# A change to a kernel

A Trainium2 kernel in Tile. Each change is traced through the code before it is run; then its result is given, and at the end why.

## The inputs

From the reference program:

~~~python
D_MODEL = 2048
BATCH = 1
SEQ = 256
DEPTH = 2
GRID_W = 64
CTX_LEN = 256
HEAD_DIM = 128
N_GROUPS = 4
GROUP_HEADS = D_MODEL // (N_GROUPS * HEAD_DIM)
GROUP_WIDTH = GROUP_HEADS * HEAD_DIM
MIX_WIDTH = N_GROUPS * GROUP_WIDTH
KV_HEADS = 2
KV_WIDTH = KV_HEADS * HEAD_DIM
DIFF_DIM = HEAD_DIM // 2
WINDOW = 128
Q_BLOCK = 128
NA_WIN_H = 8
NA_WIN_W = 16
NA_COL_BLOCK = 16
NA_KEY_COLS = NA_COL_BLOCK + NA_WIN_W
ROPE_THETA = 10000.0
EPS = 1e-6
NEG_INF = -1e30
IN_SIZES = (GROUP_WIDTH, GROUP_WIDTH, GROUP_WIDTH,
            GROUP_WIDTH, KV_WIDTH, KV_WIDTH,
            GROUP_WIDTH, GROUP_WIDTH, GROUP_WIDTH,
            GROUP_WIDTH, KV_WIDTH, KV_WIDTH,
            MIX_WIDTH)
IN_WIDTH = sum(IN_SIZES)
DEPTH_2 = 1
CHUNK = 64
N_META = 16
D_SSM = D_MODEL // 2
SSM_GROUP = 16
N_SSM_GROUPS = D_SSM // SSM_GROUP
SSM_STATE = 64
DT_MIN = 1e-3
DT_MAX = 1e-1
MLA_HEADS = 8
QK_NOPE = 128
QK_ROPE = 64
V_HEAD = 128
Q_LORA = 512
KV_LORA = 256
ROPE_BASE = 10000.0
def setup_inputs(seed=0):
    out = dict(first_inputs(seed))
    for name, value in second_inputs(seed + 1).items():
        if name != "x":
            out[name + "_2"] = value
    return out
def setup_inputs(seed=0):
    import zlib
    import numpy as np
    out = dict(_drawn_inputs(seed))
    spreads = {}
    factors = {'win_sink': 8.0,
     'qk_q_norm_g': 8.0,
     'qk_k_norm_g': 6.682,
     'lam_re_2': 162.552,
     'lam_im_2': 23.048,
     'log_dt_2': 21.616,
     'b_re_2': 8.0,
     'b_im_2': 8.0,
     'c_re_2': 8.0,
     'c_im_2': 8.0}
    for name, (base, spread) in spreads.items():
        noise = np.random.default_rng([zlib.crc32(name.encode()), seed]).standard_normal(out[name].shape)
        drawn = base * np.exp(spread * noise) if base else spread * noise
        out[name] = __import__('jax').numpy.asarray(drawn.astype(out[name].dtype))
    for name, factor in factors.items():
        out[name] = (out[name] * factor).astype(out[name].dtype)
    return out
~~~

## The kernel

This version passes the check below. Parts that the changes do not touch are left out, as marked.

~~~python
import math
from collections import deque
from contextlib import ExitStack
import numpy as np
import concourse.bass as bass
import concourse.tile as tile
from concourse import mybir
from concourse._compat import with_exitstack
F32 = mybir.dt.float32
F32R = mybir.dt.float32r
I32 = mybir.dt.int32
AF = mybir.ActivationFunctionType
ALU = mybir.AluOpType
AX = mybir.AxisListType
ADD, SUB, MUL, MAX = ALU.add, ALU.subtract, ALU.mult, ALU.max
D = 2048
# ... lines 17 to 20 left out
LAT, CTX = 2, 258
# ... lines 22 to 65 left out
NT = 272
# ... lines 67 to 197 left out
def program(ctx: ExitStack, tc: tile.TileContext, A, stop=None):
    nc = tc.nc
    V, S, P, T, SY = nc.vector, nc.scalar, nc.gpsimd, nc.tensor, nc.sync
    ctx.enter_context(tc.manual_schedule())
    const = ctx.enter_context(tc.tile_pool(name="const", bufs=1))
    wp = ctx.enter_context(tc.tile_pool(name="wp", bufs=2))
# ... lines 204 to 206 left out
    def cst(name, shape, src=None, eng=None):
# ... lines 208 to 214 left out
    class Stream:
        RB, HB = 5, 5
# ... lines 217 to 219 left out
        def add(self, key, name, u0, n, size=512):
            for u in range(n):
                self.seq.append((key, name, u0 * 65536 + u * 128 * size, size))
# ... lines 223 to 231 left out
                t = wp.tile([128, 512], F32, tag="raw", name="raw", bufs=self.RB)
# ... lines 233 to 244 left out
        def low_to(self, n):
            self.high_to(n)
            while self.low_n < min(n, len(self.seq)):
# ... lines 248 to 250 left out
                lo = wp.tile([128, 512], F32R, tag="wl", name="wl", bufs=self.HB)
# ... lines 252 to 254 left out
        def take(self, key, n, width, more=True):
# ... lines 256 to 259 left out
            for _ in range(n):
# ... lines 261 to 264 left out
                h, lo = self.hl.pop(j)
# ... lines 266 to 271 left out
    def products(ps, w, act_, ranges, k0, nk, chunk, shared=False):
# ... lines 273 to 278 left out
    def products_v(ps, w, act_, ranges, k0, nk, chunk, shared=False):
# ... lines 280 to 291 left out
    class Pipe:
        def __init__(self):
            self.wait, self.act, self.go = deque(), [], True
        def add(self, g):
            self.wait.append(g)
# ... lines 297 to 307 left out
        def post(self):
# ... lines 309 to 317 left out
    pipe, vp = Pipe(), Pipe()
# ... lines 319 to 323 left out
    later = {"pre": [], "post": []}
    def run_later(w):
        todo, later[w] = later[w], []
# ... lines 327 to 333 left out
    def post():
        run_later("post")
        pipe.post()
        if beside["vp"]:
            vp.post()
    def idle():
        evacs()
        pre()
        post()
    def drain(*pipes):
        evacs()
        while any(p.busy() for p in pipes) or later["pre"] or later["post"]:
# ... lines 346 to 352 left out
    def mm3(out, wh, wl, ah, al, start, stop):
        T.matmul(out, wh, ah, start=start, stop=False)
        T.matmul(out, wh, al, start=False, stop=False)
        T.matmul(out, wl, ah, start=False, stop=stop)
    def split(h, lo, src):
        S.copy(out=h, in_=src)
        V.tensor_tensor(out=lo, in0=src, in1=h.bitcast(F32), op=SUB)
    def gsplit(h, lo, src, g):
        S.activation(out=h, in_=src, func=AF.Copy, scale=g)
        V.scalar_tensor_tensor(out=lo, in0=src, scalar=g, in1=h.bitcast(F32), op0=MUL, op1=SUB)
# ... lines 363 to 368 left out
    def pair(key, rg, evac, before=None, prods=products):
        ps, shared = banks(rg, prods)
        for k0 in range(0, KC, 4):
# ... lines 372 to 378 left out
            post()
        pend.append(lambda: evac(ps))
    def trio(keys, rg, evac, before, prods):
        ps = [banks(rg, p)[0] for p in prods]
        for k0 in range(0, KC, 4):
            evacs()
            before(k0)
            for key, p, f in zip(keys, ps, prods):
# ... lines 387 to 390 left out
                post()
        for p, e in zip(ps, evac):
            pend.append(lambda p=p, e=e: e(p))
    ident = cst("ident", [128, 128], "ident")
    ones = const.tile([128, 1], F32, name="ones")
    V.memset(ones, 1.0)
# ... lines 397 to 413 left out
    acc272 = const.tile([128, NT], F32, name="acc272")
# ... lines 415 to 419 left out
    def small(name, n, bufs=6):
        return sm.tile([128, n], F32, tag=name, name=name, bufs=bufs)
    def colsum(pst, i, sq, w=128):
        T.matmul(pst[:w, i:i + 1], sq, ones[:, 0:1], start=True, stop=True)
    def rstd_of(pst, n, dim, name, bufs=2):
        v = small(name + "v", n, 1)
        V.tensor_scalar(v, pst[:, :n], 1.0 / dim, EPS, op0=MUL, op1=ADD)
# ... lines 427 to 433 stand in the diff
            tiles.append((t, w))
# ... lines 435 to 441 stand in the diff
            idx = [i for i, x in enumerate(tiles) if x[1] == w]
            c = slice(idx[0], idx[-1] + 1)
            V.tensor_scalar(v[:w, c], pst[:w, c], 1.0 / dim, EPS, op0=MUL, op1=ADD)
            P.tensor_tensor(out=r[:w, c], in0=v[:w, c], in1=mhalf[:w, c], op=ALU.pow)
        yield
        psb = ps_(tag)
        for i, (t, w) in enumerate(tiles):
            T.matmul(psb[:, t:t + w], r[:w, i:i + 1].to_broadcast([w, 128]), ident[:w, :w], start=True, stop=True)
        yield
        S.copy(out=out, in_=psb[:, :n])
    def run_now(g):
        for _ in g:
            pass
    def bcast(psb, r, n):
        for i in range(n):
            T.matmul(psb[:, i * 128:(i + 1) * 128], r[:, i:i + 1].to_broadcast([128, 128]), ident, start=True, stop=True)
    act = b1.enter_context(tc.tile_pool(name="act", bufs=1))
    aw = b1.enter_context(tc.tile_pool(name="aw", bufs=2))
    nH = act.tile([128, 16, 512], F32R, name="nH")
    nL = act.tile([128, 16, 512], F32R, name="nL")
    N_ = (nH, nL)
    rope = act.tile([128, 4, 256], F32, name="rope")
    S.dma_start(out=rope, in_=A["rope"])
    win = act.tile([128, 2, 128], F32, name="win")
    S.dma_start(out=win, in_=A["win"])
    nam = act.tile([128, 256], F32, name="nam")
    S.dma_start(out=nam, in_=A["na"])
    def t2k(name="t2"):
        return aw.tile([128, 512], F32, tag="t2", name=name, bufs=3)
    def p2k(name="P"):
        return aw.tile([128, 512], F32, tag="P", name=name, bufs=3)
    FULL, LATC, CTXC = (0, 512), (0, 256), (256, 512)
    DUO, TRIO = ORDER[0][:2], ORDER[1][:3]
    for l in range(2):
        for part in ("c", "")[1 - l:]:
            for j in range(4):
                for i in (DUO, TRIO)[l]:
                    W.add((l, *part) + WIN[i][0], f"win{l}", 8 * i + 2 * j, 2)
        for i in ORDER[l][3 if l else 2:]:
            W.add((l,) + WIN[i][0], f"win{l}", 8 * i, 8)
        for m in range(8 if l else 5):
            W.add((l, "o", m), f"wout{l}", 8 * m, 8)
        if l == 0:
            for c in "cl":
                for m in range(5, 8):
                    W.add((0, "o" + c, m), "wout0", 8 * m, 8)
    for p in (0, 1, 4, 5, 6, 7, 2, 3):
        W.add(("in2", p), "win2", 8 * p, 4 if p == 7 else 8)
    for p in range(6):
        W.add(("qb", p), "wqb", 2 * p, 2)
    for p in range(4):
        W.add(("kvb", p), "wkvb", 2 * p, 2)
    for p in range(8):
        W.add(("ob", p), "wob", 4 * p, 4)
    for p in range(4):
        W.add(("glu", p), "wglu", 4 * p, 4)
    for p in range(8):
        W.add(("oa", p), "woa", 4 * p, 4)
    for part, (a, b) in enumerate(((0, FA), (FA, 43))):
        for m in range(a, b):
            W.add(("up", m), "wup", 8 * m, 8)
# ... lines 503 to 506 left out
    th = t2k("th")[:, :32]
# ... lines 508 to 510 left out
    S.activation(out=thv, in_=cT, func=AF.Tanh, scale=0.5)
    V.scalar_tensor_tensor(out=cs, in0=thv, scalar=1.0, in1=cT, op0=ADD, op1=MUL)
    V.tensor_scalar(cs, cs, 0.5, None, op0=MUL)
    def mod_acc(acc, v, k, w, first):
        if first:
            V.tensor_scalar(acc, w, cs[:, k, v:v + 1], None, op0=MUL)
        else:
            V.scalar_tensor_tensor(out=acc, in0=w, scalar=cs[:, k, v:v + 1], in1=acc, op0=MUL, op1=ADD)
# ... lines 519 to 527 left out
    slot = slots()
# ... lines 529 to 540 left out
    def mod_first(q, steps):
        raw = mod_load(q)
        ps = ps_("S")
        acc = aw.tile([128, 2, 512], F32, tag=("pth", "ptl")[q // 4], name="acc", bufs=1)
        acc = [acc[:, v, :] for v in range(2)]
# ... lines 546 to 562 left out
        S.copy(out=row, in_=ps[:2, :])
        def finish():
            pt = ps_("X")
# ... lines 566 to 573 left out
    def mod_later(l, q, vs):
# ... lines 575 to 580 left out
        acc = {v: aw.tile([128, 512], F32, tag=f"acc{v}", name="acc", bufs=1) for v in vs}
        for k in range(16):
            w = raws.pop(k)
            for v in vs:
                mod_acc(acc[v], v, k, w, k == 0)
# ... lines 586 to 590 left out
        two = len(vs) == 2
        w, x = 512 if two else 256, acc[vs[-1]]
        t = t2k("fold")
        S.copy(out=t[64:, :w], in_=x[:64, 512 - w:])
        if two:
            S.copy(out=x[:64], in_=acc[0][64:])
            P.tensor_tensor(out=x[:64], in0=x[:64], in1=acc[0][:64], op=ADD)
            P.tensor_tensor(out=x[64:], in0=x[64:], in1=t[64:], op=ADD)
        else:
            S.copy(out=t[:64, :w], in_=x[64:, :w])
            P.tensor_tensor(out=x[:64, :w], in0=x[:64, :w], in1=t[:64, :w], op=ADD)
            P.tensor_tensor(out=x[64:, :w], in0=x[64:, w:], in1=t[64:, :w], op=ADD)
# ... lines 603 to 605 left out
        yield from hold()
        n = w // 128
        pt = ps_("X")
        for j in range(n):
            T.matmul(pt[:, 2 * j:2 * j + 2], x[:, j * 128:(j + 1) * 128], half, start=True, stop=True)
        yield "go"
        o = mod[l][:, :, 4 * q:4 * q + 4] if two else mod[l][:, 0, 4 * q:4 * q + 4].rearrange("p (v j) -> p v j", v=2)
        b = bmod[:, l, 4 * q:4 * q + 4]
        b = b.unsqueeze(1).to_broadcast([128, 2, 4]) if two else b.rearrange("p (v j) -> p v j", v=2)
        V.tensor_tensor(out=o, in0=pt[:, :2 * n].rearrange("p (j v) -> p v j", v=2), in1=b, op=ADD)
# ... lines 616 to 618 left out
        V.scalar_tensor_tensor(out=gsc[:, vs, k0:k1], in0=mod[l][:, vs, 16 + k0:16 + k1], scalar=1.0,
                               in1=preg[:, l, k0:k1].unsqueeze(1).to_broadcast([128, vs.stop - vs.start, k1 - k0]), op0=ADD, op1=MUL)
    def norm_in(k):
        t = t2k("nrm")
        for v, c in enumerate((LATC, CTXC)):
            S.activation(out=t[:, c[0]:c[1]], in_=hb[:, k, 2 + c[0]:2 + c[1]], func=AF.Identity,
                         scale=gsc[:, v, k:k + 1], bias=mod[0][:, v, k:k + 1])
        split(nH[:, k, :], nL[:, k, :], t)
    duo_ps = [[ps_(t) for t in tags] for tags in (("mm", "mm"), ("mm", "PT"))]
    def times_rb(j, eng):
        for k in range(4 * j, 4 * j + 4):
            eng.tensor_tensor(out=hb[:, k, 2:514], in0=hb[:, k, 2:514], in1=rb, op=MUL)
    def prod_of(i):
        return products_v if WIN[i][0][0] == "v" else products
    def first_steps(j):
        ws = []
        for i in DUO:
            ws.append(W.take((0,) + WIN[i][0], 2, 256, False))
# ... lines 637 to 640 left out
        if j < 3:
            times_rb(j + 1, P)
# ... lines 643 to 655 left out
    xacc, xacc2 = p2k("xacc"), p2k("xacc2")
    for k in range(16):
        xs = hb[:, k, 2:514]
        if k < 2:
            S.activation(out=(xacc, xacc2)[k], in_=xs, func=AF.Square)
        else:
            sq = t2k("sq")
            S.activation(out=sq, in_=xs, func=AF.Square)
            if k % 3 == 1:
# ... lines 665 to 673 stand in the diff
        mod_first(5 + j, steps)
        mod_first(1 + j, steps)
        run_now(steps)
        W.load_to(4 * j + 8)
    fins.pop(0)()
    run_now(first_steps(3))
    def dump_split(h, lo, dst):
        o = t2k("dbg")
        V.tensor_tensor(out=o[:, :h.shape[1]], in0=h.bitcast(F32), in1=lo.bitcast(F32), op=ADD)
        SY.dma_start(out=dst, in_=o[:, :h.shape[1]])
# ... lines 684 to 692 left out
    S.dma_start(out=lamt, in_=A["lam"])
    V.tensor_tensor(out=pr, in0=lamt[:, :, 0::2, :], in1=lamt[:, :, 1::2, :], op=MUL)
    sm4 = small("lam4", 4, 1)
    sm4v = sm4.rearrange("p (l i) -> p l i", i=2)
    V.tensor_reduce(out=sm4v, in_=pr, axis=AX.X, op=ADD)
    S.activation(out=sm4, in_=sm4, func=AF.Exp)
    for l in range(2):
        li = 0.8 - 0.6 * math.exp(-0.3 * l)
        V.tensor_tensor(out=lamc[:, l, 0:1], in0=sm4v[:, l, 1:2], in1=sm4v[:, l, 0:1], op=SUB)
        V.tensor_scalar(lamc[:, l, 0:1], lamc[:, l, 0:1], li, None, op0=SUB)
        V.tensor_scalar(lamc[:, l, 1:2], subg[:, l:l + 1], 0.5 * (1.0 - li), None, op0=MUL)
    def horner(q, x, cs_, first):
        V.tensor_scalar(q, x, first, None, op0=MUL)
# ... lines 706 to 708 left out
    def s5_tables():
# ... lines 710 to 717 left out
        def vexp(x, ex, em, k, r, q, e2):
            V.tensor_scalar(x, x, -87.0, 88.0, op0=MAX, op1=ALU.min)
            V.tensor_scalar(k, x, 1.4426950408889634, MAGIC, op0=MUL, op1=ADD)
            V.tensor_scalar(k, k, MAGIC, None, op0=SUB)
# ... lines 722 to 738 left out
        yield from vexp(ldt, dt, None, t[1], t[2], t[3], t[4])
# ... lines 740 to 742 left out
        V.tensor_tensor(out=x, in0=re, in1=dt, op=MUL)
        V.tensor_tensor(out=th_, in0=im, in1=dt, op=MUL)
        yield from vexp(x, s5r, em, t[4], t[5], t[6], t[7])
# ... lines 746 to 749 left out
        V.tensor_scalar(k, k, MAGIC, None, op0=SUB)
        V.scalar_tensor_tensor(out=a, in0=k, scalar=-6.28125, in1=th_, op0=MUL, op1=ADD)
        V.scalar_tensor_tensor(out=a, in0=k, scalar=-2029 / 1048576, in1=a, op0=MUL, op1=ADD)
        V.scalar_tensor_tensor(out=a, in0=k, scalar=-(2 * math.pi - 6.28125 - 2029 / 1048576), in1=a, op0=MUL, op1=ADD)
        yield
        yield
        V.tensor_scalar(a, a, 0.5, None, op0=MUL)
        V.tensor_tensor(out=x2, in0=a, in1=a, op=MUL)
        f_ = math.factorial
        horner(q, x2, [-1 / f_(11), 1 / f_(9), -1 / f_(7), 1 / f_(5), -1 / f_(3)], 1 / f_(13))
        V.scalar_tensor_tensor(out=sn, in0=q, scalar=1.0, in1=a, op0=ADD, op1=MUL)
# ... lines 761 to 763 left out
        V.tensor_scalar(c1, q, 1.0, None, op0=ADD)
        co0, si0 = pw[:, 0, 0, :], pw[:, 0, 1, :]
        V.scalar_tensor_tensor(out=com, in0=sn, scalar=-2.0, in1=sn, op0=MUL, op1=MUL)
        V.tensor_scalar(co0, com, 1.0, None, op0=ADD)
        V.scalar_tensor_tensor(out=si0, in0=sn, scalar=2.0, in1=c1, op0=MUL, op1=MUL)
# ... lines 769 to 771 left out
        V.tensor_tensor(out=nre, in0=em, in1=co0, op=MUL)
        V.tensor_tensor(out=nre, in0=nre, in1=com, op=ADD)
        V.tensor_tensor(out=nim, in0=s5r, in1=si0, op=MUL)
        V.tensor_tensor(out=inv, in0=re, in1=re, op=MUL)
        V.tensor_tensor(out=u, in0=im, in1=im, op=MUL)
        V.tensor_tensor(out=inv, in0=inv, in1=u, op=ADD)
# ... lines 778 to 780 left out
        for v, (p0, q0, op) in enumerate(((nre, nim, ADD), (nim, nre, SUB))):
# ... lines 782 to 787 left out
        for i in range(2):
# ... lines 789 to 795 left out
            for v, op in enumerate((SUB, ADD)):
                tab = t2k("tb").rearrange("p (a n c) -> p a n c", a=2, c=16)
# ... lines 798 to 800 left out
                o = t2k("bo").rearrange("p (n g c) -> p n g c", g=2, c=16)
                for g_ in range(2):
                    S.activation(out=o[:, :, g_, :], in_=tab[:, 0], func=AF.Copy, scale=half[:, g_:g_ + 1])
                P.dma_start(out=btab[v, :, n0:n0 + 16, :].rearrange("p n c -> p (n c)"), in_=o.rearrange("p n g c -> p (n g c)"))
        yield
        yield
        for j in range(8):
# ... lines 808 to 813 left out
            V.tensor_tensor(out=pw[:, j + 1, 0, :], in0=pw[:, j + 1, 0, :], in1=u, op=SUB)
# ... lines 815 to 817 left out
        for n in range(32):
            e = aw.tile([128, 2, NT], F32, tag="mraw", name="et", bufs=2)
            if n % 8 == 0:
                V.memset(e0[:, :, 0, 0:1], 1.0)
                V.memset(e0[:, :, 1, 0:1], 0.0)
                for lev in range(5):
# ... lines 824 to 826 left out
                    tab = t2k("ea").rearrange("p (v n t) -> p v n t", v=2, n=8)
# ... lines 828 to 835 left out
                    V.tensor_tensor(out=er, in0=er, in1=ta, op=SUB)
                    V.tensor_tensor(out=ei, in0=ei, in1=tb, op=ADD)
            S.copy(out=e[:, :, 0:32], in_=e0[:, n % 8])
            for lev in range(5, 9):
# ... lines 840 to 842 left out
                if lev < 8:
                    tab = t2k("eb").rearrange("p (v t) -> p v t", v=2)
# ... lines 845 to 851 left out
                V.scalar_tensor_tensor(out=er, in0=e[:, 0, :w], scalar=c, in1=ta, op0=MUL, op1=SUB)
                V.scalar_tensor_tensor(out=ei, in0=e[:, 0, :w], scalar=s_, in1=tb, op0=MUL, op1=ADD)
            P.dma_start(out=etab[n], in_=e)
    have, done_o = {}, {}
# ... lines 856 to 859 left out
    def finish_o(l, m, n, src):
        o = O_at(l, m, 0, n)
        if have.get((l, m)):
            V.scalar_tensor_tensor(out=o, in0=src[:, :n], scalar=0.5, in1=o, op0=MUL, op1=MUL)
        else:
            S.activation(out=o, in_=src[:, :n], func=AF.Copy, scale=0.5)
            have[l, m] = "o"
        done_o[l, m] = done_o.get((l, m), 0) + 1
    def evac_gate(l, m0, pss, n):
        o = [O_at(l, m0 + i, 0, n) for i in range(2)]
# ... lines 870 to 885 stand in the diff
            S.copy(out=dst[b + half:b + 2 * half], in_=src[b:b + half])
    def roped(srcs, which, dsts):
        ts = [aw.tile([128, 256], F32, tag="qr", name="qr", bufs=2) for _ in srcs]
        for t, src in zip(ts, srcs):
            swap_halves(t, src, (64, 32)[which])
        for dst, src in zip(dsts, srcs):
            V.tensor_tensor(out=dst, in0=src, in1=rope[:, 2 * which, :], op=MUL)
        for t in ts:
            P.tensor_tensor(out=t, in0=t, in1=rope[:, 2 * which + 1, :], op=MUL)
        def add():
            for t, dst in zip(ts, dsts):
                V.tensor_tensor(out=dst, in0=dst, in1=t, op=ADD)
        return add
    def split2(hs, los, srcs):
        for h, src in zip(hs, srcs):
            S.copy(out=h, in_=src)
        for h, lo, src in zip(hs, los, srcs):
            V.tensor_tensor(out=lo, in0=src, in1=h.bitcast(F32), op=SUB)
    qk, rq_of = {}, {}
    def kept(n, pss):
        while left["kp"]:
            idle()
        left["kp"] = len(pss)
        out = []
        for ps in pss:
            t = aw.tile([128, 512], F32, tag="kp", name="kp", bufs=2)
            S.copy(out=t[:, :n], in_=ps[:, :n])
            out.append(t[:, :n])
        return out
    def evac_qk(l, what, grp, i, ps2, c0, n, new=True):
# ... lines 916 to 919 left out
        h, lo = qk[what]
        nl = 256 - c0 if c0 < 256 else 0
        def heads():
            for j in range(2 if what == "q" else 0):
                hh = 2 * i + j
                kh = j if grp in "AN" else i
                vb = {"A": hh, "N": hh, "B": i, "D": 2 + i}[grp]
                left["S"] += 1
                left["PV"] += 1
                pipe.add(head(l, grp, hh, j, kh, vb, l == 0))
        if grp == "D":
            pipe.add(dnorm(l, what, i, kept(n, ps2), n, h, lo))
            heads()
            return
        src, add = [ps[:, :n] for ps in ps2], lambda: None
        if grp != "N" and nl:
            t = [t2k("qf") for m in range(2)]
            if n > nl:
                for m in range(2):
                    S.copy(out=t[m][:, nl:n], in_=src[m][:, nl:n])
            add = roped([x[:, :nl] for x in src], 1 if grp == "A" else 0, [x[:, :nl] for x in t])
            src = [x[:, :n] for x in t]
        hs, los = ([x[:, m, c0:c0 + n] for m in range(2)] for x in (h, lo))
        def high():
            add()
            for o, x in zip(hs, src):
                S.copy(out=o, in_=x)
            later["pre"].append(low)
        def low():
            for o, x, y in zip(los, src, hs):
                V.tensor_tensor(out=o, in0=x, in1=y.bitcast(F32), op=SUB)
            heads()
        later["post"].append(high)
    def sqa(src, n):
        t = aw.tile([128, 512], F32, tag="sqa", name="sqa", bufs=1)
        S.activation(out=t[:, :n], in_=src, func=AF.Square)
        return t
    def dnorm(l, what, i, raw, n, h, lo):
        yield from hold()
        yield
        nt = n // 128
        pst = ps_("X")
        for m in range(2):
            sq = sqa(raw[m], n)
            yield
            for j in range(nt):
                colsum(pst, nt * m + j, sq[:, j * 128:(j + 1) * 128])
            yield
        r = rstd_of(pst, 2 * nt, 128, "rd" + what)
# ... lines 969 to 983 left out
        add = roped(turned, 0, turned)
        yield
        add()
        split2([h[:, m, :n] for m in range(2)], [lo[:, m, :n] for m in range(2)], raw)
# ... lines 988 to 990 left out
    def evac_v(i, ps2, c0, n, new=True):
# ... lines 992 to 995 left out
        hs, los, srcs = [], [], []
        for b in range(n // 256):
            c = slice(c0 + 256 * b, c0 + 256 * b + 256)
            h, lo = (t[:, 2 * i:2 * i + 2, c].rearrange("p m (t d) -> p t m d", d=128) for t in vv["v"])
            hs.append(h)
            los.append(lo)
            srcs.append(ps2[b].rearrange("p (t m d) -> p t m d", m=2, d=128))
        split2(hs, los, srcs)
    def s_max(ps, scale, scol=None, m=None, sinkc=None):
# ... lines 1005 to 1016 left out
    def s_exp(ps, scale, out, nm, scol=None, sinkc=None):
        s = small("s", 1, 8)
        S.activation(out=out, in_=ps, func=AF.Exp, bias=nm, scale=scale if scol is None else scol, accum_out=s)
# ... lines 1020 to 1022 left out
        S.activation(out=e, in_=sinkc, func=AF.Exp, bias=nm, scale=1.0)
# ... lines 1024 to 1030 left out
    def head(l, grp, hh, qi, kh, vb, with_ctx):
        (qH, qL), (kH, kL) = qk["q"], qk["k"]
        m = HEAD0[grp] + hh
        subs = 2 if grp == "A" else 1
        scale = DIFF_SCALE if grp == "A" else HD_SCALE
        sk = sink[:, l, hh:hh + 1] if grp == "B" else None
        nb = []
        def scores(ps, sub, qa, ka, kb):
            pa, pb = (64 * sub, 64 * sub + 64) if grp == "A" else (0, 128)
            mm3(ps, qH[pa:pb, qi, qa:qa + 128], qL[pa:pb, qi, qa:qa + 128],
                kH[pa:pb, kh, ka:kb], kL[pa:pb, kh, ka:kb], True, True)
        def lat_scores(qt):
            if grp == "N" and qt == 0:
                t = p2k("nab").rearrange("p (a b) -> p a b", a=2)
                SY.dma_start(out=t, in_=A["nab"][l, hh])
                nb.append(t)
            out = []
            for s_ in range(subs):
                ps = ps_("S")
                scores(ps, s_, qt * 128, 0, 512)
                out.append(ps)
# ... lines 1052 to 1058 left out
        def soft(pss, qts, n):
            if nb and len(nb) == 1:
                V.scalar_tensor_tensor(out=nb[0], in0=nb[0], scalar=1.0 / HD_SCALE,
                                       in1=nam.unsqueeze(1).to_broadcast([128, 2, 256]), op0=MUL, op1=ADD)
                nb.append(True)
            out, nms, sums = [None] * subs, {}, {}
            for i in reversed(range(subs)):
                out[i] = p2k()
                for c, qt in enumerate(qts):
                    p = pss[i][:, c * n:c * n + n]
                    scol = rq_of[hh][:, qt:qt + 1] if grp == "D" else None
                    mx = None
                    if n == 512 and grp == "N":
# ... lines 1072 to 1076 left out
                    if n == 512 and grp == "B":
# ... lines 1078 to 1080 left out
            for i in reversed(range(subs)):
                for c, qt in enumerate(qts):
                    scol = rq_of[hh][:, qt:qt + 1] if grp == "D" else None
                    sums[i, c] = s_exp(pss[i][:, c * n:c * n + n], scale, out[i][:, c * n:c * n + n], nms[i, c], scol, sk)
            return out, sums, n, len(qts)
        def norm(x):
            out, sums, n, cnt = x
            for c in range(cnt):
                o = [t[:, c * n:c * n + n] for t in out]
                rs = [s_inv(*sums[i, c]) for i in range(subs)]
                if grp == "A":
# ... lines 1092 to 1097 left out
            return out[0]
        def lat_t(p):
            pt = ps_("PT")
            for j in range(4):
                T.transpose(pt[:, j * 128:(j + 1) * 128], p[:, j * 128:(j + 1) * 128], ident)
            return pt
        pth = []
        def lat_e(qt, pt):
# ... lines 1106 to 1112 stand in the diff
                mm3(po[:, a:a + 256], vH[:, vb, 128 * kt:128 * kt + 128], vL[:, vb, 128 * kt:128 * kt + 128],
                    pth[0][:, i, :], pth[1][:, i, :], i == 0, i == len(kts) - 1)
        s0 = lat_scores(0)
        yield
        x0 = soft(s0, (0,), 512)
        yield
        s1 = lat_scores(1)
        if not with_ctx:
            left["S"] -= 1
        yield
        p0 = norm(x0)
        x1 = soft(s1, (1,), 512)
        yield
        pt0 = lat_t(p0)
        if with_ctx:
# ... lines 1128 to 1143 stand in the diff
        n = 256
        if with_ctx:
            n = 512
            pt = ps_("PT")
            for qt in range(2):
                for kt in range(2):
                    T.transpose(pt[:, kt * 256 + qt * 128:kt * 256 + qt * 128 + 128],
                                pc[:, qt * 256 + kt * 128:qt * 256 + kt * 128 + 128], ident)
            yield
            pth[:] = [aw.tile([128, 4, 256], F32R, tag=t, name=t, bufs=1) for t in ("pth", "ptl")]
            split(pth[0][:, :2, :], pth[1][:, :2, :], pt.rearrange("p (k q) -> p k q", q=256))
# ... lines 1155 to 1158 left out
        if grp != "A":
# ... lines 1160 to 1162 left out
        sq = sqa(po[:, :n], n)
        if have.get((l, m)):
            V.scalar_tensor_tensor(out=o, in0=po[:, :n], scalar=lamc[:, l, 1:2], in1=o, op0=MUL, op1=MUL)
        else:
            S.activation(out=o, in_=po[:, :n], func=AF.Copy, scale=lamc[:, l, 1:2])
            have[l, m] = "o"
        yield
        yield from hold()
        pst = ps_("X")
        for j in range(n // 128):
            colsum(pst, j, sq[:, j * 128:(j + 1) * 128])
        yield
        r = rstd_of(pst, n // 128, 128, "rs")
# ... lines 1176 to 1179 left out
        V.tensor_tensor(out=o, in0=psb[:, :n], in1=o, op=MUL)
        done_o[l, m] = done_o.get((l, m), 0) + 1
# ... lines 1182 to 1186 left out
        if key[0] == "g":
            return lambda ps: evac_gate(l, 2 * key[1], ps, n)
        return lambda ps: evac_qk(l, key[0], key[1], key[2], ps, rg[0], n, new)
    def layer_in(l):
        for i in ORDER[l][3 if l else 2:]:
            key = WIN[i][0]
            rg = FULL if l == 0 or key[0] in "kv" else LATC
            pair((l,) + key, rg, in_evac(l, key, rg), prods=prod_of(i))
# ... lines 1195 to 1200 stand in the diff
            n = rg[1] - rg[0]
            acc = accs[l]() if m2 == 0 else acc_of[0]
            acc_of[0] = acc
            for m in range(2):
                k = 2 * m2 + m
                S.copy(out=O_at(l, k, rg[0], rg[1]), in_=ps[m][:, :n])
# ... lines 1207 to 1216 stand in the diff
            ks = range(k0, k0 + 4)
            while any(done_o.get((l, k)) != 2 for k in ks):
                idle()
            split2([nH[:, k, :n] for k in ks], [nL[:, k, :n] for k in ks], [O_at(l, k, 0, n) for k in ks])
        return f
    def trans(v, zacc, done):
        c0 = 256 * v
        sl = slice(c0, c0 + 256)
        xs = {}
        def load(j):
            t = aw.tile([128, 4, 256], F32, tag=("pth", "ptl")[j % 2], name="xs", bufs=1)
            SY.dma_start(out=t, in_=A["xc"][:, 4 * j:4 * j + 4, sl])
            xs[j] = t
        def scaled(j):
            for k in range(4 * j, 4 * j + 4):
                z = O_at(0, k, c0, c0 + 256)
                (V if k % 2 else P).tensor_tensor(out=z, in0=z, in1=rb[:, :256], op=MUL)
        load(0)
# ... lines 1235 to 1241 stand in the diff
        for j in range(4):
            if j < 3:
                scaled(j + 1)
            for k in range(4 * j, 4 * j + 4):
                z = O_at(0, k, c0, c0 + 256)
                V.scalar_tensor_tensor(out=z, in0=z, scalar=gpo[:, v, k:k + 1], in1=xs[j][:, k - 4 * j, :], op0=MUL, op1=ADD)
                if k == 0:
                    S.activation(out=hacc, in_=z, func=AF.Square)
                else:
                    sq = t2k("sq")
                    S.activation(out=sq[:, :256], in_=z, func=AF.Square)
                    P.tensor_tensor(out=hacc, in0=hacc, in1=sq[:, :256], op=ADD)
            if j < 2:
                load(j + 2)
            yield
# ... lines 1257 to 1263 stand in the diff
        def f(k0):
            ks = range(k0, k0 + 4)
            two = [t2k("nrm"), t2k("nrm")]
            ts = [t[:, i * 256:i * 256 + 256] for t in two for i in range(2)]
            hs, los = ([x[:, k, c0:c0 + 256] for k in ks] for x in N_)
            shift = [mod[1][:, v, k:k + 1] for k in ks]
            for i, k in enumerate(ks):
                z, row = O_at(0, k, c0, c0 + 256), done[v][:, :256]
                V.scalar_tensor_tensor(out=ts[i], in0=z, scalar=gsc[:, v, k:k + 1], in1=row, op0=MUL, op1=MUL)
            for i in range(4):
                S.activation(out=hs[i], in_=ts[i], func=AF.Identity, bias=shift[i])
            for i in range(4):
                V.scalar_tensor_tensor(out=los[i], in0=ts[i], scalar=shift[i], in1=hs[i].bitcast(F32), op0=ADD, op1=SUB)
        return f
    for q in range(8, 12):
        vp.add(mod_later(0, q, (0, 1)))
    for q in range(8):
        vp.add(mod_later(1, q, (0, 1)))
    for q in range(8, 12):
        vp.add(mod_later(1, q, (0,)))
    for i, ps in zip(DUO, duo_ps):
        pend.append(lambda ps=ps, f=in_evac(0, WIN[i][0], FULL): f(ps))
    layer_in(0)
    if stop == "att0":
        drain(pipe, vp)
# ... lines 1289 to 1293 left out
    for m in range(5, 8):
        out_pair(0, (0, "oc", m), m, CTXC)
    evacs()
    while left["mod"] > 0:
        idle()
    beside["vp"] = False
    gains(1, 0, 16)
    for v in range(2):
# ... lines 1302 to 1314 stand in the diff
    if stop == "l0":
        drain(pipe)
        SY.dma_start(out=A["dbg"], in_=hb[:, :, 2:514])
        b1.close()
        return
    beside["vp"] = True
    layer_in3("", LATC, normed(0, done), False)
    vp.add(s5_tables())
# ... lines 1323 to 1325 left out
    drain(pipe, vp)
    V.tensor_tensor(out=gpo[:, 0, :], in0=mod[1][:, 0, 32:48], in1=postg[:, 1, :], op=MUL)
# ... lines 1328 to 1331 left out
    m2 = b2.enter_context(tc.tile_pool(name="m2", bufs=1))
    mw = b2.enter_context(tc.tile_pool(name="mw", bufs=2))
    PSB.update(mm=2, bu0=1, bu1=1, y=1, S=1, PT=1, O=1)
    lock["PT"] = False
    def mt_(name, shape, dt=F32, src=None):
        t = m2.tile(list(shape), dt, name=name)
        if src:
            SY.dma_start(out=t, in_=A[src])
# ... lines 1340 to 1374 left out
    def pair2(key, nk, act_, ranges, evac, before=None, tags=None):
# ... lines 1376 to 1380 left out
        ps = None
        k0 = 0
        while k0 < nk:
# ... lines 1384 to 1387 left out
            w = W.take(key, nu, 256)
            pre()
            W.ahead(nu)
            if ps is None:
                ps = [ps_(t) for t in tags]
            products(ps, w, act_, ranges, k0, nk, lambda t, k: t[k])
            k0 += len(w)
            post()
# ... lines 1396 to 1402 stand in the diff
        n = len(tiles)
        for i, (a, b) in enumerate(tiles):
            colsum(pst, i, acc[:, a:b], b - a)
        yield
        r, v = small(name, n, 1), small(name + "v", n, 1)
        for i, (a, b) in enumerate(tiles):
            V.tensor_scalar(v[:b - a, i:i + 1], pst[:b - a, i:i + 1], 1.0 / dim, EPS, op0=MUL, op1=ADD)
            P.tensor_tensor(out=r[:b - a, i:i + 1], in0=v[:b - a, i:i + 1], in1=mhalf[:b - a, 0:1], op=ALU.pow)
        done(r)
    def add_sq(acc, src, first, n, scale=1.0):
        if first:
            S.activation(out=acc, in_=src, func=AF.Square, scale=scale)
        else:
            sq = tw("sq")
            S.activation(out=sq[:, :n], in_=src, func=AF.Square, scale=scale)
            P.tensor_tensor(out=acc, in0=acc, in1=sq[:, :n], op=ADD)
    R = {}
    def keep(name):
# ... lines 1421 to 1427 stand in the diff
        S.activation(out=msq, in_=meta, func=AF.Square)
        V.tensor_reduce(out=acc272[:, 0:16], in_=msq.rearrange("p k t -> p t k"), axis=AX.X, op=ADD)
        V.tensor_tensor(out=meta, in0=meta, in1=mixg.unsqueeze(2).to_broadcast([128, 16, 16]), op=MUL)
        x2v = [t.rearrange("p (k t) -> p k t", t=NT) for t in (XH, XL)]
        split(x2v[0][:, :, 0:16], x2v[1][:, :, 0:16], meta)
    def tokens(k0):
        ks = range(k0, k0 + 4)
        ts = [tw("zr")[:, :256] for _ in ks]
        hs = [hb[:, k, LAT:LAT + 256] for k in ks]
        for i, k in enumerate(ks):
            (P if i in (2,3) else V).tensor_tensor(out=ts[i], in0=hb[:, k, CTX:CTX + 256], in1=R["z"], op=MUL)
        for i, k in enumerate(ks):
            V.scalar_tensor_tensor(out=hs[i], in0=ts[i], scalar=gpo[:, 0, k:k + 1], in1=hs[i], op0=MUL, op1=ADD)
        if k0 == 0:
            meta_in()
        both_split([x2[0][k][:, 16:] for k in ks], [x2[1][k][:, 16:] for k in ks], hs, [mixg[:, k:k + 1] for k in ks])
        for i, k in enumerate(ks):
            add_sq(acc272[:, 16:], hs[i], k == 0, 256)
    pace = {"s5": 6, "late": 3}
    def s5():
# ... lines 1448 to 1459 left out
        def rotate(n, bu, e):
# ... lines 1461 to 1468 left out
            V.tensor_tensor(out=a3, in0=a4, in1=a3, op=SUB)
# ... lines 1470 to 1473 left out
            for i, (x, w, x_, w_, op) in enumerate(((a2, co, a4, si, ADD), (a4, co, a2, si, SUB))):
                o, o_ = ring(f"pr{i}", NT, 3), ring("pr", NT, 1)
                P.tensor_tensor(out=o, in0=x, in1=w, op=MUL)
                P.tensor_tensor(out=o_, in0=x_, in1=w_, op=MUL)
                P.tensor_tensor(out=o, in0=o, in1=o_, op=op)
                out.append(o)
            return out
        todo = deque()
        def gelu(j, yps):
            y, w = ring("gy", NQ, 1), ring("gw", NQ, 1)
            def a():
                V.scalar_tensor_tensor(out=y, in0=uF(j), scalar=dsk[:, j:j + 1], in1=yps[:, 14:NT], op0=MUL, op1=ADD)
                S.activation(out=w, in_=y, func=AF.Square, scale=math.sqrt(0.044715))
# ... lines 1487 to 1493 left out
            def d():
                V.tensor_tensor(out=uu[1][j][:, :NQ], in0=gF(j), in1=uu[0][j][:, :NQ].bitcast(F32), op=SUB)
# ... lines 1496 to 1500 left out
        def late_y():
# ... lines 1502 to 1505 left out
            for v, p in enumerate(parts):
                T.matmul(yps[0][:, :NT], c[:, v, :], p, start=(i == 0 and v == 0), stop=(i == 3 and v == 1))
            if i == 3:
                gelu(n // 4, yps[0])
        for n in range(35):
            if n < 32 and n % 4 == 0:
                pt = ps_("bu0")
                for v in range(2):
                    T.transpose(pt[:, v * 128:v * 128 + 128], bd[:, v, :], ident)
                yield
                split(bT[0], bT[1], pt[:, :256].rearrange("p (v q) -> p v q", v=2))
# ... lines 1517 to 1550 left out
    def both_split(hs, los, srcs, gs=None):
# ... lines 1552 to 1576 left out
    def ev_u0(ps):
        def done(row):
# ... lines 1579 to 1616 left out
        ps = ps_("mm")
# ... lines 1618 to 1629 left out
    in2(0, ev_u0, before=tokens)
# ... lines 1631 to 1655 left out
    def mla_head(h, j, kk, vv2):
# ... lines 1657 to 1675 left out
        def turn(t):
            pt = ps_("PT")
# ... lines 1678 to 1700 left out
        pt = turn(t0)
# ... lines 1702 to 1706 left out
        pt = turn(t1)
# ... lines 1708 to 1727 left out
        ps = [ps_("mm"), ps_("mm")]
# ... lines 1729 to 1751 left out
    drain(pipe)
# ... lines 1753 to 1755 left out
    ps = ps_("S")
# ... lines 1757 to 1765 left out
    V.tensor_reduce(out=mm_[:2], in_=ps3, axis=AX.X, op=MAX)
    V.tensor_tensor(out=pm, in0=ps3, in1=mm_[:2].unsqueeze(2).to_broadcast([2, 8, 16]), op=SUB)
    S.activation(out=pm, in_=pm, func=AF.Exp, scale=MS)
    V.tensor_reduce(out=mm_[:2], in_=pm, axis=AX.X, op=ADD)
    V.reciprocal(mm_[:2], mm_[:2])
    V.tensor_tensor(out=pm, in0=pm, in1=mm_[:2].unsqueeze(2).to_broadcast([2, 8, 16]), op=MUL)
    pt = ps_("PT")
# ... lines 1773 to 1775 left out
    S.copy(out=pmT, in_=pt[:16, :16])
# ... lines 1777 to 1780 left out
    S.copy(out=ym, in_=po[:, :16].rearrange("p (h t) -> p h t", t=2))
    V.tensor_tensor(out=ysq, in0=ym, in1=ym, op=MUL)
    V.tensor_reduce(out=ACC2[:, 0:2], in_=ysq.rearrange("p h t -> p t h"), axis=AX.X, op=ADD)
    V.tensor_tensor(out=ym, in0=ym, in1=oag.unsqueeze(2).to_broadcast([128, 8, 2]), op=MUL)
# ... lines 1785 to 1825 left out
    V.tensor_scalar(bglu, bglu, 0.5, None, op0=MUL)
    V.tensor_scalar(ong, ong, 0.5, None, op0=MUL)
# ... lines 1828 to 1831 left out
    drain(pipe, vp)
# ... lines 1833 to 1838 left out
    m2 = b3.enter_context(tc.tile_pool(name="m3", bufs=1))
# ... lines 1840 to 1848 left out
    def ev_up(m, i):
        def rest(t, v):
            a = tw("a")[:, :256]
            S.activation(out=a, in_=t[:, 2:], func=AF.Identity, scale=convw[:, 2, m:m + 1], bias=convb[:, m:m + 1])
            yield
            V.scalar_tensor_tensor(out=a, in0=t[:, 1:257], scalar=convw[:, 1, m:m + 1], in1=a, op0=MUL, op1=ADD)
            V.scalar_tensor_tensor(out=a, in0=t[:, 0:256], scalar=convw[:, 0, m:m + 1], in1=a, op0=MUL, op1=ADD)
            yield
            S.activation(out=a, in_=a, func=AF.Silu)
            P.tensor_tensor(out=v, in0=v, in1=a, op=MUL)
            yield
            yield "go"
            split(yy[0][i], yy[1][i], v)
# ... lines 1862 to 1886 left out
        V.scalar_tensor_tensor(out=o, in0=hb[:, k, 2:NQ], scalar=fing[:, k:k + 1], in1=R["f"], op0=MUL, op1=MUL)
# ... lines 1888 to 1904 left out
~~~

## The check

Each version is built for the chip and then run in the instruction-level simulator with its race detector on. The run must end, and the outputs must be finite and agree with the reference within bounds. A version can fail by a data race, a semaphore race, a deadlock, NaN or inf, wrong values, a read of memory that it has not written, or a refusal by the build. The simulator fills memory that was never written with NaN and refuses most reads of bytes that still belong to an earlier tile. Tile gives a tile its slot at its first write; tiles of one tag take their slots in the order in which the code first writes them, while other ready work may be reordered; a deadlock over slots is found when the kernel is built.

## Change 1, to the kernel above

~~~diff
--- before.py
+++ after.py
@@ -427,7 +427,7 @@
         r = small(name, n, bufs)
         P.tensor_tensor(out=r, in0=v, in1=mhalf[:, :n], op=ALU.pow)
         return r
-    def rstd_row(tag, acc, n, dim, out, first=0):
+    def rstd_row(tag, accs, n, dim, out, first=0):
         tiles, t = [], 0
         while t < n:
             w = min(128, n - t) if t or not first else first
@@ -435,7 +435,8 @@
             t += w
         pst = ps_(tag)
         for i, (t, w) in enumerate(tiles):
-            colsum(pst, i, acc[:, t:t + w], w)
+            for j, acc in enumerate(accs):
+                T.matmul(pst[:w, i:i + 1], acc[:, t:t + w], ones[:, 0:1], start=j == 0, stop=j == len(accs) - 1)
         yield
         v, r = small("rv", 4, 1), small("rr", 4, 1)
         for w in sorted({w for _, w in tiles}):
@@ -665,9 +666,8 @@
                 P.tensor_tensor(out=xacc2, in0=xacc2, in1=sq, op=ADD)
             else:
                 V.tensor_tensor(out=xacc, in0=xacc, in1=sq, op=ADD)
-    V.tensor_tensor(out=xacc, in0=xacc, in1=xacc2, op=ADD)
     rb = p2k("rb")
-    run_now(rstd_row("O", xacc, 512, D, rb))
+    run_now(rstd_row("O", [xacc, xacc2], 512, D, rb))
     times_rb(0, V)
     for j in range(3):
         steps = first_steps(j)
@@ -870,16 +870,14 @@
         t = [t2k("gt")[:, :n] for i in range(2)]
         for i in range(2):
             S.activation(out=t[i], in_=pss[i][:, :n], func=AF.Tanh, scale=0.5)
-        def rest():
-            for i in range(2):
-                got = have.get((l, m0 + i))
-                V.scalar_tensor_tensor(out=t[i] if got else o[i], in0=t[i], scalar=1.0, in1=pss[i][:, :n], op0=ADD, op1=MUL)
-                if got:
-                    P.tensor_tensor(out=o[i], in0=t[i], in1=o[i], op=MUL)
-                else:
-                    have[l, m0 + i] = "g"
-                done_o[l, m0 + i] = done_o.get((l, m0 + i), 0) + 1
-        later["post"].append(rest)
+        for i in range(2):
+            got = have.get((l, m0 + i))
+            V.scalar_tensor_tensor(out=t[i] if got else o[i], in0=t[i], scalar=1.0, in1=pss[i][:, :n], op0=ADD, op1=MUL)
+            if got:
+                P.tensor_tensor(out=o[i], in0=t[i], in1=o[i], op=MUL)
+            else:
+                have[l, m0 + i] = "g"
+            done_o[l, m0 + i] = done_o.get((l, m0 + i), 0) + 1
     def swap_halves(dst, src, half):
         for b in range(0, 128, 2 * half):
             S.copy(out=dst[b:b + half], in_=src[b + half:b + 2 * half])
@@ -1106,7 +1104,9 @@
             if qt == 0:
                 pth[:] = [aw.tile([128, 4, 256], F32R, tag=t, name=t, bufs=1) for t in ("pth", "ptl")]
             q = slice(qt * 128, qt * 128 + 128)
-            split(pth[0][:, :, q], pth[1][:, :, q], pt.rearrange("p (k q) -> p k q", q=128))
+            h_, lo_, src = pth[0][:, :, q], pth[1][:, :, q], pt.rearrange("p (k q) -> p k q", q=128)
+            S.copy(out=h_, in_=src)
+            return lambda: V.tensor_tensor(out=lo_, in0=src, in1=h_.bitcast(F32), op=SUB)
         def pv(po, kts, a):
             vH, vL = vv["v"]
             for i, kt in enumerate(kts):
@@ -1128,16 +1128,18 @@
             sc = ctx_scores()
             left["S"] -= 1
         yield None if with_ctx else "go"
-        lat_e(0, pt0)
+        lo = lat_e(0, pt0)
         p1 = norm(x1)
         if with_ctx:
             xc = soft(sc, (2, 3), 256)
+        lo()
         yield
         pt1 = lat_t(p1)
         yield "go"
-        lat_e(1, pt1)
+        lo = lat_e(1, pt1)
         if with_ctx:
             pc = norm(xc)
+        lo()
         yield
         po = ps_("O")
         pv(po, range(4), 0)
@@ -1195,6 +1197,7 @@
     def layer_in3(part, rg, before, new):
         keys = [WIN[i][0] for i in TRIO]
         trio([(1, *part) + key for key in keys], rg, [in_evac(1, key, rg, new) for key in keys], before, [prod_of(i) for i in TRIO])
+    tails = []
     accs, acc_of = (lambda: p2k("zacc"), lambda: acc272[:, 16:]), [None]
     def out_pair(l, key, m2, rg, before=None):
         def f(ps):
@@ -1207,10 +1210,13 @@
                 if k == 0:
                     S.activation(out=acc, in_=ps[m][:, :n], func=AF.Square)
                 else:
-                    sq = t2k("sq")
-                    S.activation(out=sq[:, :n], in_=ps[m][:, :n], func=AF.Square)
+                    sq = t2k("sq")[:, :n]
+                    S.activation(out=sq, in_=ps[m][:, :n], func=AF.Square)
+                    if m2 == 7:
+                        tails.append(sq)
+                        continue
                     a = acc if acc.shape[1] == n else acc[:, rg[0]:rg[1]]
-                    P.tensor_tensor(out=a, in0=a, in1=sq[:, :n], op=ADD)
+                    P.tensor_tensor(out=a, in0=a, in1=sq, op=ADD)
         pair(key, rg, f, before)
     def y_split(l, n):
         def f(k0):
@@ -1235,7 +1241,7 @@
         load(1)
         rb = p2k("rb")
         hacc = rb[:, 256:]
-        yield from rstd_row("O", zacc[:, sl], 256, D, rb[:, :256])
+        yield from rstd_row("O", [a[:, sl] if a.shape[1] > 256 else a for a in zacc], 256, D, rb[:, :256])
         scaled(0)
         yield "go"
         yield
@@ -1257,7 +1263,7 @@
             yield
         for _ in range(3 if v else 0):
             yield
-        yield from rstd_row("O", hacc, 256, D, rb[:, :256])
+        yield from rstd_row("O", [hacc], 256, D, rb[:, :256])
         done[v] = rb
     def normed(v, done):
         c0 = 256 * v
@@ -1302,13 +1308,15 @@
         V.tensor_tensor(out=gpo[:, v, :], in0=mod[0][:, v, 32:48], in1=postg[:, 0, :], op=MUL)
     done = {}
     zacc = acc_of[0]
-    pipe.add(trans(1, zacc, done))
+    pipe.add(trans(1, [zacc] + tails, done))
+    tails.clear()
     for m in range(5, 8):
         out_pair(0, (0, "ol", m), m, LATC)
     evacs()
     while 1 not in done:
         idle()
-    pipe.add(trans(0, zacc, done))
+    pipe.add(trans(0, [zacc] + tails, done))
+    tails.clear()
     layer_in3("c", CTXC, normed(1, done), True)
     while 0 not in done:
         idle()
@@ -1396,7 +1404,7 @@
         pend.append(lambda: evac(ps))
     def rms_row(acc, n, dim, tag, done):
         out = ring("row", NT, 3)[:, :n]
-        yield from rstd_row(tag, acc, n, dim, out)
+        yield from rstd_row(tag, acc if isinstance(acc, list) else [acc], n, dim, out)
         done(out)
     def rms_cols(acc, tiles, dim, name, tag, done):
         pst = ps_(tag)
@@ -1421,7 +1429,7 @@
         def f(r):
             R[name] = r
         return f
-    run_now(rms_row(acc272[:, 16:], 256, D, "PT", keep("z")))
+    run_now(rms_row([acc272[:, 16:]] + tails, 256, D, "PT", keep("z")))
     def meta_in():
         S.copy(out=hb[:, :, 0:2], in_=meta[:, :, 14:16])
         msq = mw.tile([128, 16, 16], F32, tag="e", name="msq", bufs=2)
~~~

### Trace

1. The hunks, in order.
- `rstd_row`: takes a list `accs`; the column sums accumulate over the list in one PSUM column, with `start=j == 0`.
- Setup: the add of `xacc2` into `xacc` is removed, and both go to `rstd_row`.
- `evac_gate`: the deferred `rest` becomes immediate code; tag "t2", PSUM `pss`.
- `lat_e`: the high half is copied at once, and the low half is returned as a lambda called after `norm`/`soft`; touches `pth`, `ptl` and bank "PT".
- `out_pair`: at `m2 == 7` the two square tiles (tag "t2", bufs 3) go into `tails` and are not added.
- `trans` and its callers: `zacc` becomes a list with the tails, and `tails.clear()` follows.
- `rms_row`: accepts a list; the call for "z" passes `[acc272[:, 16:]] + tails`.

2. `rstd_row` bits. Each column i gets `start` on j=0 and `stop` on the last j, and the groups run one after another. With 512 columns and two accumulators, column 0 has two matmuls, then column 1. The `start` of column 1 clears has_written bits over the bank (the Trainium skill, PSUM page), but column 0's group is complete and its data stays. Shapes: `acc[:, t:t+w]` is [128,128] against `ones` [128,1], and the output is `pst[:w, i:i+1]`. This closes: no group is open when another starts.

3. Setup. `xacc` is written at k=0 and `xacc2` at k=1 by `S.activation`, then both are added to in place. Both are complete before the matmuls, and the sum is linear. Tag "P" has 3 slots: `xacc`, `xacc2`, `rb`. The next P tile comes after `run_now`. Closed.

4. `evac_gate`. `t[i]` is written by S tanh, V then reads `t[i]` and PSUM `pss[i]`, and P reads only SBUF `t[i]` and `o[i]`. V has one PSUM input. `have` is read and set in the same call, so a `finish_o` before or after takes the matching branch. Tag "t2" holds two "gt" tiles for a shorter time than before. Closed.

5. `lat_e`. For qt=0: `S.copy` writes `pth[0][:, :, 0:128]`; then come `norm(x1)` and possibly `soft(sc)`; then `lo()` has V read `pt0` and the high half and write `pth[1]`. Does anything retake bank PT before `lo()`? The next "PT" tile is `lat_t(p1)`, after the yield that follows `lo()`. For qt=1, `lo()` precedes the yield before `pv`. The locals `h_`, `src` are bound per call, so the lambda has no late-binding fault. Closed by `lo()` standing before `pt1 = lat_t(p1)`.

6. Tails of the context half. In `out_pair(0, (0,"oc",7), 7, CTXC)` the loop gives k=14 and k=15; each takes `t2k("sq")[:, :n]`, n=256, and both are kept. Two of the three "t2" slots stay held until `trans(1)` reads them. Before that comes `while left["mod"] > 0: idle()`, where `mod_later` may take `t2k("fold")`. One fold at a time fits the third slot if slots come from a free pool. This place is only a possible fault. In `trans(1)` the first step reads the tails through `rstd_row`, ahead of its own "sq" tiles. Slicing: `zacc` is 512 wide and gets `sl`; a tail is 256 wide and is passed whole. The values are right.

7. Tails of the latent half. `pair` for ("ol",7) appends its evacuation, and the following `evacs()` runs it, so tails = sq14, sq15, both "t2". `trans(1)` by then: the three "ol" pairs give 4 posts each (k0 = 0, 4, 8, 12), 12 in all. If it advances one yield per post, posts 1 to 3 cover `rstd_row`, 4 and 5 reach "go" and the plain yield, and 6 to 12 cover j=0..3, which hold its "sq" tiles. These are then over before the new tails are made. No clash at that pace.

8. Next: `pipe.add(trans(0, [zacc] + tails, done))`. What does `add` do? `self.wait.append(g)` only, so no matmul on the tails is issued yet. After `tails.clear()` comes `layer_in3("c", CTXC, normed(1, done), True)`, which calls `trio`. Its first trip: `evacs()`, then `before(0)`. In `normed`, `two = [t2k("nrm"), t2k("nrm")]`: two more "t2" tiles, written by V before any `post()`. Count over tag "t2", bufs 3: sq14, sq15, nrm a, nrm b = 4 live.

9. Can a slot come free in time? nrm a (k=0,1) gets the third slot. It is free once the S and V instructions of `normed` have read it, but those are emitted after the writes of `ts[2]` and `ts[3]` in nrm b. All four V writes come first (`for i, k in enumerate(ks)`), then four S copies, then four V subtractions that read nrm a. V is strict FIFO by the Trainium skill (TensorE page), and under the kernel's `tc.manual_schedule()` it issues in code order, so V's write of `ts[2]` cannot wait for V's later read of `ts[0]`. Nrm b therefore needs the slot of a tail.

10. Who releases a tail? Only the matmuls in the first `rstd_row` of `trans(0)`, run from a `post()`. The first `post()` in `trio` follows the products of the first key with `W` units for k0=0. Those products need `nH[:, 0..3]`, and k=2,3 come from nrm b. Matmuls start and complete in program order (the same skill page), so the tail matmuls stand behind products that wait for V, and V waits for the tail slot. The cycle is: V write of nrm b, tail matmul, product on k=2, `hs[2]` by S, V write of nrm b.

11. Could the scheduler lift the tail matmuls ahead? The kernel enters `tc.manual_schedule()`, which suggests code order; the lines in `trio` that are left out (387 to 390) come after `before(k0)` anyway. The old code had no such hold: `sq` was consumed at once by `P.tensor_tensor`, leaving all three slots free for "nrm".

12. Layer 1 tails. Those tiles live in pool `aw`, entered on `b1`, and are read at `run_now(rms_row([acc272[:, 16:]] + tails, ...))`, after pools `m2` and `mw` are opened. `acc272` is in `const`, but the tails are not. Lines 1328 to 1331, which may close `b1`, are left out; if they do, this reads a tile of a released pool.

13. Weighing. The slot cycle at `before(0)` of the first `trio` follows from printed counts: four live tiles in three slots, with the releasing matmul queued behind its dependents. It stands earlier in the program than the read of step 12. The forecast is a deadlock over the "t2" slots, found at the build.

Verdict before the run: it deadlocks (chance of passing: 4 in 100).

### Result

The version deadlocked.

~~~text
DeadlockException: Deadlock detected!
Tile raw_10754 (needed by I-10755, InstDMACopy from kernel.py::233) is waiting for a slot of tag 'raw' (without tag= or offset=, a tile's tag is its name) of pool 'wp' (bufs=5); all of that tag's slots are held by raw_10621, raw_10659, raw_10661, raw_10695, raw_10697.
Tile nrm_10733 (needed by I-10736, InstTensorScalarPtr from kernel.py::1278) is waiting for a slot of tag 't2' of pool 'aw' (bufs=3); all of that tag's slots are held by nrm_10732, sq_10724, sq_10727.
If the tiles on a line above must be live at the same time, raise bufs= for their tag or give some of them another tag.
  line 1908, in kernel: with _tile.TileContext(nc) as tc:
~~~

## Trying a fix

Steps 8 to 10 found this: nrm_10733 waits at line 1278 on nrm_10732 and tails sq_10724, sq_10727, all 3 "t2" slots; raw_10754 likely waits downstream. Layer 0's tails need other slots. Step 12's layer 1 tails likely outlive `aw`, so they are added to `acc272` again.

~~~diff
--- before.py
+++ after.py
@@ -1211,7 +1211,8 @@
                     S.activation(out=acc, in_=ps[m][:, :n], func=AF.Square)
                 else:
-                    sq = t2k("sq")[:, :n]
+                    last = l == 0 and m2 == 7
+                    sq = (aw.tile([128, 512], F32, tag="kp", name="sqk", bufs=2) if last else t2k("sq"))[:, :n]
                     S.activation(out=sq, in_=ps[m][:, :n], func=AF.Square)
-                    if m2 == 7:
+                    if last:
                         tails.append(sq)
                         continue
~~~

Tag "kp" has 2 slots of the same shape, so no space is added. Layer 0's `dnorm` work is over once `y_split` has passed, and each pair of tails is read by a `rstd_row` issued before the next "kp" writes, which leaves all 3 "t2" slots to `normed`. Layer 1 passes an empty `tails` to `rms_row`. The risks are a hidden use of "kp" and a later fault that the deadlock covered; both look small. Chance of passing: 80 in 100.

The patched version passed the check.

The run confirms that moving layer 0's tails to "kp" removes the deadlock; the patched version was not run on a chip. It cures the fault for the check. For layer 1 it gives up summing the last two squares by matmuls, and they are added to `acc272` again. That `l == 0` condition was not tested alone. The try guessed there at left-out lines, and the order of "kp" uses rests partly on them too.

## Why change 1 failed

The deciding rule is in the message together with the code's order: a tile waits while all slots of its tag are held, so the instruction that frees a slot must not stand behind work that needs the waiting tile. Before the change `P.tensor_tensor` read each `sq` right after its write, with no deferred reader between, so all three slots were open to `normed` when `before(k0)` ran.

On a chip. The build stops while the instructions are being ordered, so no program exists and nothing reaches a chip.

The trace in hindsight. Steps 8 to 10 decided it, counting sq, sq, nrm, nrm against three slots and placing the releasing matmuls behind the products. The message confirms the count and the holders.

One detail of step 9 is false: of the four V instructions that write `los`, only the first two read nrm a, and the other two read nrm b. Its conclusion holds, since the first two still stand behind the write of `ts[2]`. Step 8's "only" for `add` rests on printed lines that are followed by a gap.

As to the tails of layer 1 in step 12, the deadlock came first, and the patched version makes no such tails. The possible slot shortage of step 6 did not stop the build first. Step 7's pace rests on left-out `Pipe` lines. Step 11 leans on a guess about `tc.manual_schedule()`, and step 12 on left-out lines.

To carry over. When a change keeps scratch tiles alive for a reader that is issued later, count them and the tiles of that tag that the code writes before that reader, against `bufs`, and check whether the releasing instruction stands behind work that needs those new tiles.
